# A change to a kernel

A Trainium2 kernel in Tile. Each change is traced through the code before it is run; then its result is given, and at the end why.

## The inputs

From the reference program:

~~~python
D_MODEL = 1024
BATCH = 1
SEQ = 256
DEPTH = 2
GRID_W = 64
CTX_LEN = 256
N_MIXERS = 2
NORM_EPS = 1e-6
RW_HEAD = 64
RW_HEADS = D_MODEL // RW_HEAD
DECAY_LORA = 64
AAA_LORA = 64
GATE_LORA = 128
LNX_EPS = 64e-5
DA_HEADS = 8
DA_HEAD = D_MODEL // (2 * DA_HEADS)
QBLOCK = 128
ROPE_BASE = 10000.0
ROPE_FREQS = DA_HEAD // 4
N_GROUPS = 4
EXPERTS_PER_GROUP = 8
TOP_K_IN_GROUP = 2
D_EXPERT = D_MODEL // 4
kernel_name = 'hybrid_rwkv7_diffattn_hmoe_prefix_dit'
~~~

The reference program's inputs, by name, type and shape:

~~~text
x: float32 [1, 256, 1024]
c: float32 [1, 1024]
ctx: float32 [1, 256, 1024]
c_ctx: float32 [1024]
norm1_g: float32 [2, 1024]
norm2_g: float32 [2, 1024]
w_mod: float32 [2, 1024, 6144]
b_mod: float32 [2, 6144]
rw_mu: float32 [1, 6, 1024]
rw_w_rkv: float32 [1, 3, 1024, 1024]
rw_w0: float32 [1, 2, 1024]
rw_w1: float32 [1, 2, 1024, 64]
rw_w2: float32 [1, 2, 64, 1024]
rw_a0: float32 [1, 2, 1024]
rw_a1: float32 [1, 2, 1024, 64]
rw_a2: float32 [1, 2, 64, 1024]
rw_g1: float32 [1, 1024, 128]
rw_g2: float32 [1, 128, 1024]
rw_k_k: float32 [1, 1024]
rw_k_a: float32 [1, 1024]
rw_r_k: float32 [1, 16, 64]
rw_lnx_g: float32 [1, 1024]
rw_lnx_b: float32 [1, 1024]
rw_w_o: float32 [1, 1024, 1024]
da_w_qkv: float32 [1, 1024, 3072]
da_q_norm_g: float32 [1, 64]
da_k_norm_g: float32 [1, 64]
da_lam_q1: float32 [1, 64]
da_lam_k1: float32 [1, 64]
da_lam_q2: float32 [1, 64]
da_lam_k2: float32 [1, 64]
da_subln_g: float32 [1, 128]
da_w_o: float32 [1, 1024, 1024]
moe_router_g: float32 [2, 1024, 4]
moe_router_g_b: float32 [2, 4]
moe_router_e: float32 [2, 4, 1024, 8]
moe_router_e_b: float32 [2, 4, 8]
moe_w_gate: float32 [2, 4, 8, 1024, 256]
moe_w_up: float32 [2, 4, 8, 1024, 256]
moe_w_down: float32 [2, 4, 8, 256, 1024]
~~~

## The kernel

This version passes the check below. Parts that the changes do not touch are left out, as marked.

~~~python
import math
from contextlib import ExitStack
import numpy as np
import concourse.bass as bass
import concourse.tile as tile
from concourse import mybir
F32 = mybir.dt.float32
F32R = mybir.dt.float32r
BF16 = mybir.dt.bfloat16
I32 = mybir.dt.int32
AF = mybir.ActivationFunctionType
OP = mybir.AluOpType
AX = mybir.AxisListType
PSUM = bass.MemoryType.PSUM
P = 128
# ... lines 16 to 20 left out
NCH = T // CH
# ... lines 22 to 90 left out
def _rope():
# ... lines 92 to 99 left out
    for r in range(P):
        j = r % 64
        ax, hf, f = j // 32, (j % 32) // 16, j % 16
        C[r] = cos[:, ax, f]
        S[r] = sin[:, ax, f] * (-1 if hf == 0 else 1)
# ... lines 105 to 109 left out
def _consts():
# ... lines 111 to 142 left out
    for which in range(2):
        off = 0
        out = []
        for n, v in c.items():
# ... lines 147 to 151 left out
            out.append(v)
        parts.append(np.concatenate(out, 1))
    return parts
_consts()
AT_POS = dict(
    core=[16, 22, 29, 34, 34, 39],
    next=[4, 5, 11, 15, 18],
# ... lines 159 to 201 left out
d3 v p b4*2 f5*3 b4 c3 v g4 c3 b4 f5 y3*2 c3 g4 f5 v p b4 c3*2 d3*2 f5 v p b4 c3 b4 d3 y3 b4 y3 f5 c3 d3 b4*2 p f5
c3 v d3 f5 g4 y3 g4 y3 d3 c3 g4 b5 f5 d3 c3 d3 g4 c3 g4 b5 f5 d3*2 p f5 c3*2 y3 g4*2 y3*2 t5 c4 d4 t5 f5 n3*2 g5 f5
d4 c4 f5 d4 c4 t5 y4*2 g5 b5 t5 d4 c4 d4 t5 g5 y4*2 c4*2 d4 f5 p b5*2 t5 n3 c4 b5 t5 c4 p t5 f5 c4 t5 d4 y4 n3 c4 d4
t5 p b5 f5 d4 b5 n3 y4 c4 d4 p f5*2 c4 d4 y4 b5 d4 y4 c4 d4 n3 b5 p b5 n3 g5 v g5 p b5*2 n3 g5 d4 c4 b5 d4 b5 c4 t5
b5 d4 v g5 c4 d4 b5 t5 y4*2 c4 v d4 p c4 d4*2 n3 y4 c4 y4 f6 c4 p b5 n3 b5 n3*2 g5 t5 d4 c4 d4 b5 c4 p t5*2 b5 d4 v
c4 b5 d4 y4 g5 y4 c4 p d4 g5 d4 c4 d4 b5 c4 y4*2 c4 g5 d4 c4 b5 c4 d4 p g5 b5 c4 n3*2 g5 d4 b5 f6 b5*2 y4*2 c4 b5 f6
d4 p c4 f6 d4 y4 b5 y4 v d4 f6*2 c4 b5 c4 d4 p f6 b5 c4 f6 d4 c4 b5 d4 v c4 f6*2 d4 y4 b5 y4 c4 f6 d4 p b5*2 f6 b5
c4 p d4 c4 b5 f6 d4 y4 b5 f6 p b5 g5 y4 g5 d4 c4 f6 v g5 d4 p g5 c4 b5 g5 b5 f6 d4 b5 c4 b5*2 d4 f6 v f6 d4 g5 p
g5*2 f6 v d4 g5 d4 c4 g5 f6 b5 f6 y4*2 c4 p g5*2 b5 v f6 p b5 f6 c4 b5 d4 b5 f6*3 c4 d4 y4 b5*2 y4 f6 p c4 f6 c4 v
d4*2 b6 c4*2 f6 c5 y4 f6 y4*2 t6 b6 g6 f6 c5 f6 d5 n4*2 b6 f6 d5 c5 d5 y5 g6 b6*2 p n4 d5 b6 p d5 t6 c5 d5 n4 c5*2
y5 t6 p c5 n4 d5 b6 n4 p g6 y5*2 d5 g6 c5 n4 p b6 v b6 p c5 g6 d5 b6 f6 t6 b6 d5 t6 y5 b6 y5 c5 g6 t6 d5 c5 d5 n4
f6*2 c5 d5 c5 y5 b6 y5 p d5 c5 b6 c5 n4 d5 t6 c5 p b6 d5 b6 n4 c5 b6 d5 y5*2 p t6 n4 c5 d5 b6 n4 d5*2 c5 b6 c5 y5*2
p d5 c5 b6 c5 g6 d5 v g6 c5 p g6 d5 b6 t6 g6 c5 d5 b6 y5 t6 y5 t6 c5 p d5 c5 n4*2 t6 d5 c5 b6 d5 g6 p c5 d5 f7 c5 b6
d5 v c5 b6 p d5 b6 g6 d5 b6 f7 d5 b6 d5 c5 d5 b6 f7 g6 c5 f7 b6 p d5 c5 f7*2 g6 c5 d5 y5 g6 f7 y5 v g6 p d5 f7 c5 g6
v b6 c5 d5 f7*2 c5 p b6 f7 d5 t6 b6 d5 f7 b6 t6*2 p b6 f7 b6 y5 f7 b6*2 y5 b6 y5 f7 b6 y5 d5 c5 b6 y5*2 g6 d5 c5 b6
c5 d5 f7 c5 p g6 c5 b6 v*2 d5 p c5 f7*2 b6 p f7 g6*2 c5 f7 b6 p c5 f7 y5 b6 y5 d5 y5 b6 y5 c5 d5 c5 y5 f7 d5 y5 b6*3
f7*4 b6*2 c5 g6*2 c5 d5 c5*2 d5 f7 b7 d5*2 f7 y5 g6*2 y5*2 t7 c6 g7 n5*2 c6 f7 d6 t7 b7 g7 c6 f7 y6 d6 n5 t7 c6 f7
c6*2 t7 y6*2 f7 t7 d6 t7 c6 n5 c6*2 f7 b7 n5 c6 d6 g7 y6 d6 b7 y6 d6 c6 b7 n5 c6*2 d6 b7 t7 d6 n5 c6 g7 c6 g7 b7 g7
f7 c6 b7 d6 c6 g7 n5 y6 d6 f7*2 y6 c6 d6 c6*3 y6*2 d6*2 g7 t7 c6 n5 t7 c6 d6 n5 c6 g7 d6 c6 d6 n5*2 g7 d6 t7 b7 y6*2
g7 c6 d6 c6 n5*2 d6*2 y6*2 g7*2 c6 d6 b7 c6 d6 b7 t7 c6 g7*2 d6 c6 w c6 t7*2 y6 g7 c6*2 y6 t7*2 g7 d6 c6 g7 b7 d6 c6
b7 d6 y6 d6 y6 g7 c6 d6 g7 d6 c6 d6 g7 y6 c6 y6 d6 g7 c6*2 g7 b7 c6 d6 c6 b7 y6 d6 y6 g7*2 d6 w b7 c6 d6 b7 c6 d6 b7
w c6 d6 b7 c6 d6 b7 w c6 d6 b7 d6 c6 d6 y6 b7 w c6*2 d6 b7 y6*2 b7 d6 w d6 b7 y6 b7 y6 d6 w b7 d6 y6 b7 d6 y6*2 w d6
w b7 d6 b7 w d6*2 b7 y6*2 b7 w n6*2 b7 n6 b7*2 w b7 n6 w b7 n6 b7 n6 b7 w b7 n6 b7*2 w n6 b7*3 w b7*2 n6 w b7 n6
b7*2 w n6 b7*2 w n6 w n6*2 c7 d7 w c7 d7 c7 y7 d7 w y7 d7 w c7 d7*2 c7*2 y7 w d7 c7 d7 c7 y7 w d7 c7 d7 c7 y7 w d7
c7 d7 c7*2 d7 y7 w c7 d7 c7 y7 d7 w c7 d7 c7 d7 y7 w y7*2 c7 w d7 c7*2 d7*2 y7 w c7 d7 c7 d7 y7 w c7 d7 c7 d7 y7 w
c7 d7 c7 d7 c7 d7 y7 w c7 d7 c7 d7 y7 w c7 d7 c7 d7 y7 w y7*2 c7 w d7 c7*2 d7*2 y7 w c7 d7 c7 d7 y7 w c7 d7 c7 d7 y7
w c7 d7 c7 d7 c7 d7 y7 w c7 d7 c7 d7 y7 w c7 d7 c7 d7 y7 w y7*2 c7 w d7 c7 d7 y7 w c7 d7 c7 d7 y7 w c7*2 d7*2 y7*3 w
n7*3 w n7*2 w n7 w n7 w*2 n7 w*2 n7*2 w n7*2 w n7*2 w*2
"""
def scan_order():
    for w in SCAN.split():
        n, _, m = w.partition("*")
        for _ in range(int(m or 1)):
# ... lines 235 to 241 stand in the diff
        two = [([(0, 64), (1, 64)], 0), ([(6, 64), (7, 64)], 256)]
        four = [([(2 + i, 32) for i in range(4)], 128)] + [([(8 + 4 * j + i, 32) for i in range(4)], 384 + 128 * j)
                                                          for j in range(6)]
    else:
        big = [([(2 + i, 96), (30 + i, 32)], 128 + 128 * i) for i in range(2)]
        two = [([(0, 64), (1, 64)], 0)] + [([(4 + 2 * i, 64), (5 + 2 * i, 64)], 384 + 128 * i) for i in range(5)]
        four = [([(14 + 4 * j + i, 32) for i in range(4)], 1024 + 128 * j) for j in range(4)]
    kinds = dict(A=big, P=two, Q=four)
    return [kinds[c].pop(0) for c in ORDER[layer]]
def expert_loads(layer):
    return [(r, c) for es, _ in expert_units(layer) for c in range(3) for r, _ in es]
class Ring:
    def __init__(self):
        self.got, self.todo, self.pools = {}, [], []
    def third(self, dtype=F32):
        self.pools.append(self.pools.pop(0))
        pool, tag, bufs = self.pools[-1]
        return pool.tile([P, 2048], dtype, name="ring", tag=tag, bufs=bufs)
    def more(self, n):
        while n and self.todo:
            if self.todo[0] in (None, "further"):
                return
            f, *a = self.todo.pop(0)
            f(*a)
            n -= 1
class Prog:
    def __init__(self, tc, A, out, dbg=None, stop=None):
        self.tc, self.nc, self.A, self.out = tc, tc.nc, A, out
        self.dbg = dbg or {}
        self.stop = stop
        self.consts2 = None
    def dump(self, name, ap):
        if name in self.dbg:
# ... lines 275 to 379 left out
    def rwkv(self):
        tc, nc, A = self.tc, self.nc, self.A
        with ExitStack() as es:
# ... lines 383 to 400 left out
            xp = self.es.enter_context(tc.tile_pool(name="xp", bufs=1, side="right"))
            self.open_stream(xp)
            segs = ((0, slice(0, NC_)), (1, slice(NC_, T)))
            self.out_proj(self.zs, "wo0", 0, segs, "n2_0", T, self.XP, range(NE, KT))
    def open_stream(self, pool):
        self.xp = pool
# ... lines 407 to 411 left out
    def rwkv_features(self):
# ... lines 413 to 415 left out
        with ExitStack() as es:
            fa = es.enter_context(tc.tile_pool(name="f_a", bufs=1))
            pp = es.enter_context(tc.tile_pool(name="f_ps", bufs=2, space=PSUM))
            xT = fa.tile([P, KT, T], F32, name="xT")
            nc.sync.dma_start(xT, A["xT"])
            ss = pp.tile([P, T], F32, name="ss", tag="ss", bufs=1)
# ... lines 422 to 428 left out
            self.gemv_bank(0, 0, fa, pp, fa, wb=4, tags=(("gv", 1), ("gv", 1)))
# ... lines 430 to 436 left out
            lps = [pp.tile([P, T], F32, name=f"lps{j}", tag="acc", bufs=6) for j in range(6)]
# ... lines 438 to 479 left out
    def rwkv_scan_body(self):
# ... lines 481 to 485 left out
        with ExitStack() as es:
            sb = es.enter_context(tc.tile_pool(name="s_sb", bufs=1))
            ps = es.enter_context(tc.tile_pool(name="s_ps", bufs=1, space=PSUM))
# ... lines 489 to 493 left out
            def pair(o, a, b, start, stop=True):
                for hs in HS:
                    nc.tensor.matmul(o[hs], a[hs], b[hs], start=start, stop=stop, skip_group_check=True)
# ... lines 497 to 522 left out
            def stream(todo):
                parts = [(p, j, k) for p, j in todo for k in range(KT)]
                got = []
                def fetch(n):
                    if n < len(parts):
# ... lines 528 to 532 left out
                        got.append((w, m))
# ... lines 534 to 547 left out
            def feats(p, st, first=False):
# ... lines 549 to 556 left out
                at2 = sb.tile([P, 2, T], F32, name="at", tag="at", bufs=1)
# ... lines 558 to 595 left out
                def norm(i):
# ... lines 597 to 599 left out
                    elif i == 1:
                        nc.scalar.activation(kk, s2[0], AF.Ln, bias=self.epsc[:, 1:2])
                    elif i == 2:
# ... lines 603 to 605 left out
                def bonus(i):
# ... lines 607 to 609 left out
                    elif i == 1:
                        nc.vector.scalar_tensor_tensor(s, s, self.vec("r_k", p), rkv[0], op0=OP.mult, op1=OP.mult)
                    elif i == 2:
# ... lines 613 to 711 left out
            def turns(p, st):
# ... lines 713 to 724 left out
                for z, cg in ((z, cg) for z in range(2) for cg in range(2)):
                    t = ps.tile([P, 4, P], F32, name="tp", tag="g", bufs=3)
# ... lines 727 to 758 left out
            def solve(p, st):
# ... lines 760 to 771 left out
                hf = (slice(0, 16), slice(16, 32))
                def turn(q, v):
                    o = 32 * q + 16 * v
                    nc.vector.transpose(W[:, hf[v]], n[:, o:o + 16, None, :].to_broadcast([P, 16, 2, 16]))
                def first(v):
                    nc.scalar.activation(L[:, hf[v]], W[:, hf[v]], AF.Copy, scale=qm[:, 0:1])
                def second(v):
                    nc.vector.scalar_tensor_tensor(L[:, hf[v]], W[:, hf[v]], qm[:, 1:2], L[:, hf[v]], op0=OP.mult,
# ... lines 780 to 810 left out
                tp = ps.tile([P, 16, 32], F32, name="tl", tag="sv", bufs=1)
                Q = [(slice(64 * h, 64 * h + 32), slice(64 * h + 32, 64 * h + 64)) for h in range(2)]
                for j in range(16):
                    z, c = j // 8, j % 8
                    for h, (q0, q1) in enumerate(Q):
                        nc.tensor.matmul(tp[q1, j, :], NN[q0, z, c, 32:64], Dv[q0, j, :], start=True, stop=True,
# ... lines 817 to 820 left out
                for q0, q1 in Q:
                    nc.scalar.copy(TL[q1], tp[q1])
# ... lines 823 to 829 left out
                xp = ps.tile([P, 2, NCH, 32], F32, name="xp", tag="sv", bufs=1)
                for c in range(NCH):
                    for h, (q0, q1) in enumerate(Q):
                        nc.tensor.matmul(xp[q0, 0, c, :], TL[q1, c, :], DT[q1, c, :], start=True, stop=True,
                                         tile_position=(64 * h + 32, 64 * h))
                        nc.tensor.matmul(xp[q1, 1, c, :], DT[q1, 8 + c, :], TL[q1, 8 + c, :], start=True, stop=True,
# ... lines 836 to 838 left out
                for h, (q0, q1) in enumerate(Q):
                    nc.scalar.copy(LX[q0, 0, :, 32:64], xp[q0, 0])
                    nc.scalar.copy(LX[q1, 1, :, 0:32], xp[q1, 1])
# ... lines 842 to 882 left out
                py = st["py"] = ps.tile([P, T], F32, name="py", tag="py", bufs=1)
# ... lines 884 to 895 left out
            def finish(p, st):
# ... lines 897 to 932 left out
                else:
                    self.zs.append(y)
                yield
            def partial():
# ... lines 937 to 942 left out
                def load(m):
                    w = sb.tile([P, KT, P], F32, name="wo", tag=("f2", "at")[m % 2], bufs=1)
# ... lines 945 to 950 left out
                for m in range(KT):
# ... lines 952 to 954 left out
                    o = ps.tile([P, T], F32, name="po", tag="mm", bufs=1)
# ... lines 956 to 980 left out
            for step in scan_order():
                next(gens[step], None)
# ... lines 983 to 1021 left out
    def out_proj(self, zs, wname, layer, segs, gname, TT, load_res, ks=range(KT)):
        tc, nc, A, X = self.tc, self.nc, self.A, self.X
        m2 = self.modcols(layer, 2)
        with ExitStack() as es:
# ... lines 1026 to 1028 left out
            pp = es.enter_context(tc.tile_pool(name="o_ps", bufs=2, space=PSUM))
            k0, n = ks[0], len(ks)
            ws = []
            for p in range(KT):
                w = wp.tile([P, n, P], F32, name="wo", tag="wo", bufs=KT)
                nc.sync.dma_start(w, A[wname][p, :, k0:k0 + n, :])
                ws.append(w)
# ... lines 1036 to 1039 left out
            ss = pp.tile([P, TT], F32, name="o_ss", bufs=1)
            lt = pp.tile([36, TT], F32, name="lt", bufs=1)
            lp = pp.tile([P, TT // P, 36], F32, name="lp", bufs=1)
# ... lines 1043 to 1050 left out
            for p in range(KT):
                ps = pp.tile([P, TT], F32, name="o_prj", tag="prj", bufs=3)
# ... lines 1053 to 1060 left out
                if p == 1:
                    wf = self.router_front(layer, segs, sp, pp.tile([P, 2, 36], F32, name="bsp", bufs=1), sc,
# ... lines 1063 to 1070 left out
    def attention(self):
# ... lines 1072 to 1075 left out
        ring = self.ring
        segs = ((0, slice(0, NC_)), (1, slice(NC_, T)))
        lat = slice(NC_, T)
        with ExitStack() as es:
# ... lines 1080 to 1082 left out
            with ExitStack() as es2:
                es2.enter_context(tc.manual_schedule(engines=ENGINES))
                pp = es2.enter_context(tc.tile_pool(name="a_ps", bufs=1, space=PSUM))
# ... lines 1086 to 1096 left out
                lp = pp.tile([P, 2], F32, name="lamp", tag="av")
# ... lines 1098 to 1103 left out
                LO = [self.xp.tile([P, 4, T], F32R, name="ALO", tag=f"H{i}") for i in range(2)]
# ... lines 1105 to 1136 left out
                def product(h, which):
                    c, cs = h // 2 * 3 + (0 if which else 2), slice(h % 2 * P, h % 2 * P + P)
                    n0 = 0 if which else NC_
                    ps = pp.tile([P, T - n0], F32, name="a_prj", tag="prj", bufs=2)
                    return ps, lambda k: three(ps, w_of(c, k, cs), (hi(k, slice(n0, T)), lo(k, slice(n0, T))), k)
                def value(g, i, tag, bufs):
                    ps = pp.tile([P, 2 * P], F32, name="v_prj", tag=tag, bufs=bufs)
# ... lines 1144 to 1164 left out
                def turned(h):
                    d = st[h]
                    rw, sqk, sqq = d["rw"], d["sqk"], d["sqq"]
                    s2 = pp.tile([P, T], F32, name="q_ss", tag="ss")
                    nc.tensor.matmul(s2, self.cst("blk"), sqk, start=True, stop=True)
                    qs = pp.tile([P, 2, 2], F32, name="qs", tag="av")
# ... lines 1171 to 1174 left out
                    sw = pp.tile([P, 2, NC_], F32, name="q_sw", tag="sw")
# ... lines 1176 to 1219 left out
                def core(h):
# ... lines 1221 to 1225 left out
                    def scores(qt):
                        s = d["s"] = pp.tile([P, 2, T], F32, name="scp", tag="sc")
# ... lines 1228 to 1245 left out
                    def flip(qt):
                        tp = pp.tile([P, 4, P], F32, name="atp", tag="atp")
                        for kt in range(4):
                            nc.tensor.transpose(tp[:, kt, :], es[qt, 0][:, kt * P:(kt + 1) * P], ident)
                        nc.scalar.copy(AT[:, qt], tp)
# ... lines 1251 to 1265 left out
                    av = pp.tile([P, 2, P], F32, name="av", tag="av")
# ... lines 1267 to 1281 left out
                    zp = pp.tile([P, 2, P], F32, name="zp", tag="av")
# ... lines 1283 to 1289 left out
                def at(*gens):
                    for i in range(40):
                        for g, pos in gens:
                            for _ in range(pos.count(i)):
                                next(g, None)
# ... lines 1295 to 1304 left out
                def out_steps():
                    for hs in (range(5), (5,), (6,), (7,)):
                        for c, h in ((c, h) for c in range(4) for h in hs):
                            if h == 0:
                                ops[c] = pp.tile([P, 2, NC_], F32, name="o_prj", tag=("prj", "prj", "sw", "ss")[c],
# ... lines 1310 to 1318 left out
                ss = pp.tile([P, T], F32, name="a_ss", tag="ss")
                s01 = splits([0, 1, 2])
                for k in range(KT):
# ... lines 1322 to 1325 left out
                    for _ in range(3):
                        next(s01, None)
# ... lines 1328 to 1346 left out
                ZH = self.xp.tile([P, KT, NC_], F32R, name="ZH", tag="X0")
# ... lines 1348 to 1353 left out
                for h in range(7):
                    c = cores[h]
                    gens = [(c, AP["core"])]
                    if h > 0:
                        gens.insert(0, (cores[h - 1], AP["next"]))
                    gens.append((turned(h), AP["turned"]))
                    g = h // 2
                    if h % 2 == 0:
                        gens.append((vals(g, 2), AP["val"]))
                        if h < 6:
                            gens.append((splits([3 * g + 3]), AP["splitk"]))
                            gens.append((splits([3 * g + 4]), AP["splitv"]))
                        else:
                            gens.append((splits([1], "o"), AP["splitv"]))
                    else:
                        gens.append((vals(g + 1, 0), AP["val"]))
                        gens.append((splits([3 * g + 5]), AP["splitk"]))
                        if h == 5:
                            gens.append((splits([0], "o"), AP["splitv"]))
                    gens.append((proj(h + 1), AP["proj"]))
                    at(*gens)
                op = out_steps()
                at((cores[6], AP["next7"]), (turned(7), AP["turned7"]),
# ... lines 1377 to 1383 left out
                ss = pp.tile([P, NC_], F32, name="o_ss", tag="atp")
                rt = pp.tile([P, 2, T], F32, name="rt", tag="sc")
# ... lines 1386 to 1389 left out
                for c in range(4):
                    next(op)
# ... lines 1392 to 1400 left out
                H2 = self.xp.tile([P, KT, NC_], F32, name="H2", tag="H0")
# ... lines 1402 to 1404 left out
    def open_ring(self):
        tc, nc, A = self.tc, self.nc, self.A
        pool = self.es.enter_context(tc.tile_pool(name="ring", bufs=8, side="right"))
# ... lines 1408 to 1418 left out
        ring = self.ring = Ring()
        ring.pools = [(pool, "ring", 8)] * 8
# ... lines 1421 to 1426 left out
        ring.todo = experts(0, STATIC[0]) + ["further"]
        for g in range(4):
            for i, c in enumerate((4 + g, 8 + g, g)):
                ring.todo.append((load, ("q", 3 * g + i), A["wqkv"][c]))
                if 3 * g + i == 3:
                    ring.todo.append(None)
        ring.todo += [(load, ("o", c), A["wo1"][c]) for c in range(4)] + experts(1, STATIC[1]) + ["further"]
        if self.stop == "attn0":
            ring.todo = ring.todo[7:]
        ring.more(8)
    def moe(self, layer, TT):
        tc, nc, A = self.tc, self.nc, self.A
        NT = TT // P
        shapes = expert_units(layer)
        C0, cap = P * len(shapes), 128
        X, h2 = self.X, self.h2
        ident = self.cst("ident")
        ring = self.ring
        third, more = ring.third, ring.more
        wrt, brt = self.wrt[:, layer], self.brt[:, layer]
        with ExitStack() as es:
            mp = es.enter_context(tc.tile_pool(name=f"m{layer}", bufs=1))
            pp = es.enter_context(tc.tile_pool(name=f"m{layer}p", bufs=1, space=PSUM))
            rp_ = es.enter_context(tc.tile_pool(name=f"m{layer}r", bufs=1))
            xp = es.enter_context(tc.tile_pool(name=f"m{layer}x", bufs=1))
            manual = tc.manual_schedule(engines=ENGINES)
            manual.__enter__()
            def st(name, *shape):
                return rp_.tile([P] + list(shape), F32, name=name)
            def bc(t, n):
                return t[:, :, None].to_broadcast([P, NT, n])
            if layer == 0:
                HI, LO = (mp.tile([P, NT, 4, 256], F32R, name=n) for n in ("HI", "LO"))
            else:
# ... lines 1461 to 1472 stand in the diff
                tp = tp.rearrange("p (a c) -> p a c", a=2)
                nc.scalar.copy(HI[:, i, o], tp)
                lows.append(lambda: nc.vector.tensor_tensor(LO[:, i, o], tp, HI[:, i, o].bitcast(F32), OP.subtract))
            def low(n):
                for _ in range(n):
                    lows.pop(0)()
# ... lines 1479 to 1485 stand in the diff
            for n, (i, hf) in enumerate(early[:7]):
                if n in (0, NT):
                    warm(rp[:, 0:4].rearrange("p a b -> p (a b)"), WARM[layer][n > 0])
                rows(i, hf)
            warm(rp[:, 0:4].rearrange("p a b -> p (a b)"), WARM[layer][2])
            lg = self.lg[:, 0:NT]
            def first_max(vals, mx, rc, n, name):
                eq = st(name + "q", NT, n)
                nc.vector.tensor_tensor(eq, vals, bc(mx, n), OP.is_ge)
                nc.vector.tensor_tensor(eq, eq, self.cst(rc)[:, None, :].to_broadcast([P, NT, n]), OP.mult)
                m = st(name + "m", NT)
                nc.vector.tensor_reduce(m, eq, AX.X, OP.max)
                oh = st(name + "o", NT, n)
                nc.vector.tensor_tensor(oh, eq, bc(m, n), OP.is_equal)
                return oh
            gl = lg[:, :, 0:4]
            gm = st("gm", NT)
            nc.vector.tensor_reduce(gm, gl, AX.X, OP.max)
            ohg = first_max(gl, gm, "r4", 4, "c")
            te = st("te", NT, 4, 8)
            nc.vector.tensor_tensor(te, lg[:, :, 4:36].rearrange("p n (g e) -> p n g e", e=8),
                                    ohg[:, :, :, None].to_broadcast([P, NT, 4, 8]), OP.mult)
            el = st("el", NT, 8)
            nc.vector.tensor_reduce(el, te.rearrange("p n g e -> p n e g"), AX.X, OP.add)
            m1 = st("m1", NT)
            nc.vector.tensor_reduce(m1, el, AX.X, OP.max)
            oh1 = first_max(el, m1, "r8", 8, "a")
            el2 = st("el2", NT, 8)
            nc.vector.scalar_tensor_tensor(el2, oh1, -1e30, el, op0=OP.mult, op1=OP.add)
            m2 = st("m2", NT)
            nc.vector.tensor_reduce(m2, el2, AX.X, OP.max)
            oh2 = first_max(el2, m2, "r8", 8, "b")
            Ms = []
            for j, oh in enumerate((oh1, oh2)):
                m = st(f"M{j}", NT, 4, 8)
                nc.vector.tensor_tensor(m, ohg[:, :, :, None].to_broadcast([P, NT, 4, 8]),
                                        oh[:, :, None, :].to_broadcast([P, NT, 4, 8]), OP.mult)
                Ms.append(m.rearrange("p n g e -> p n (g e)"))
            M = rp_.tile([P, NT, 32], F32R, name="M")
            nc.vector.tensor_tensor(M, Ms[0], Ms[1], OP.add)
            rp, cn = rp[:, 0:NT], rp[:, NT]
            for i in range(NT):
                for j in range(i + 1):
                    nc.tensor.matmul(rp[:, i, :], trR[:, int(j < i)], M[:, j, :], start=(j == 0), stop=(j == i))
            for i in range(NT):
                nc.tensor.matmul(cn, trR[:, 1], M[:, i, :], start=(i == 0), stop=(i == NT - 1))
            low(2)
            for i, hf in early[7:]:
                rows(i, hf)
            rk = st("rk", NT, 32)
            nc.vector.scalar_tensor_tensor(rk, rp, 1.0, M.bitcast(F32), op0=OP.add, op1=OP.mult)
            nc.vector.tensor_scalar(rk, rk, 1.0, None, op0=OP.subtract)
            rank = st("rank", NT, 32)
            nc.scalar.copy(rank, rp)
            cnt = st("cntr", 32)
            nc.scalar.copy(cnt, cn)
            def by_count():
                nonlocal rkp, base, erow, ids
# ... lines 1544 to 1550 stand in the diff
                nc.vector.tensor_reduce(pos, cmp, AX.X, OP.add)
                nc.vector.tensor_tensor(own[0:32], pos[0:32], ident[0:32, 0:32], OP.mult)
                poc = st("poc", 1)
                nc.vector.tensor_reduce(poc[0:32], own[0:32], AX.X, OP.add)
                nc.vector.tensor_scalar(perm[0:32], self.cst("iota")[0:32, 0:32], poc[0:32], None, op0=OP.is_equal)
                rt = pp.tile([32, TT], F32, name="rt", tag="y", bufs=3)
                for i in range(NT):
                    nc.tensor.transpose(rt[:, i * P:(i + 1) * P], rk[:, i, :], ident)
                rts = xp.tile([32, TT], F32, name="rts", tag="OT", bufs=2)
                nc.scalar.copy(rts, rt)
                yield
                pr = pp.tile([P, NT, 32], F32, name="pr", tag="y", bufs=3)
                ip = pp.tile([1, 32], F32, name="ip", tag="y", bufs=3)
                nc.tensor.matmul(ip, self.cst("pidx")[0:32], perm[0:32], start=True, stop=True)
                ids = rp_.tile([1, 32], I32, name="ids")
                nc.vector.tensor_copy(ids, ip)
                for i in range(NT):
                    nc.tensor.matmul(pr[:, i, :], rts[:, i * P:(i + 1) * P], perm[0:32], start=True, stop=True)
                rkp = st("rkp", NT, 32)
                nc.scalar.copy(rkp, pr)
                i = ring.todo.index("further")
                ring.todo[i:i + 1] = [(load_dyn, r, c) for r, c in expert_loads(layer) if r >= STATIC[layer]]
                more(2)
                yield
                shift = st("shift", 32)
                base = st("base", 32)
                def steps(to, *terms):
                    for (s_, f), prev in zip(terms, [None] + [to] * len(terms)):
                        if prev is None:
                            nc.vector.tensor_scalar(to, s_, f[0], f[1], op0=OP.mult, op1=OP.add)
                        else:
                            nc.vector.scalar_tensor_tensor(to, s_, f, prev, op0=OP.mult, op1=OP.add)
                at_ = (2, 4, 14, 30) if layer == 0 else (2, 6, 8)
                sst = xp.tile([P, 4, 32], F32, name="sst", tag="OT", bufs=2)
# ... lines 1585 to 1588 left out
                if layer == 0:
# ... lines 1590 to 1592 left out
                    steps(base, (s2, (-3.0, -64.0)), (s4, 7.0), (s14, 13.0), (s30, -131.0))
                else:
# ... lines 1595 to 1597 left out
                    steps(base, (s2, (1.0, -64.0)), (s6, -5.0), (s8, 7.0))
                nc.vector.tensor_tensor(slope, slope, pos, OP.mult)
                nc.vector.tensor_tensor(base, base, slope, OP.add)
# ... lines 1601 to 1603 left out
            def onehots(n):
                g, h = divmod(n + 1, 2)
                if h == 0 or n == 0:
                    OHs[g] = xp.tile([P, NT, 256], F32R, name="OH", tag="OH", bufs=2)
                    XGs[g] = xp.tile([P, KT, 256], F32, name="XG", tag="XG", bufs=2)
# ... lines 1609 to 1611 left out
                at = h * P
                for part in parts:
                    (r0, w), nj = part[0], len(part)
                    o = OHs[g][:, :, at:at + nj * w].rearrange("p n (e c) -> p n e c", c=w)
                    at += nj * w
                    for i in range(NT):
                        nc.vector.tensor_tensor(o[:, i], self.cst("iota")[:, None, 0:w].to_broadcast([P, nj, w]),
                                                of[:, i, r0:r0 + nj, None].to_broadcast([P, nj, w]), OP.is_equal)
            def gather(g, k):
                if k % 2 == 0:
                    gps[0] = pp.tile([P, 2, 256], F32, name="gp", tag="ht" if g == 0 and k % 4 else "xg", bufs=1)
                    if g + k == 0:
                        warm(gps[0][:, 0, 0:P], WARM[layer][3])
# ... lines 1625 to 1630 left out
                                         stop=(n == 2 * NT - 1))
                        n += 1
                if k % 2:
                    nc.scalar.copy(XGs[g][:, k - 1:k + 1, c], gp[:, :, c])
            class Unit:
                pass
            def unit(n):
                u = Unit()
                u.n, u.po = n, {}
                es_, u.base = shapes[n]
                u.ne, u.w_ = len(es_), min(w for _, w in es_)
                of = [r for r, w in es_ for _ in range(w // u.w_)]
                u.nj = len(of)
                u.PW = slice(0, P)
                u.w = lambda j, c: ring.got[layer, of[j], c]
                XG, h = XGs[(n + 1) // 2], (n + 1) % 2 * P
                u.xg = lambda k, j: XG[:, k, h + j * u.w_:h + (j + 1) * u.w_]
                return u
            def up(u, k):
                if k == 0:
                    u.pg = pp.tile([P, 512], F32, name="pg", tag="gu", bufs=1)
                for j in range(u.nj):
                    nc.tensor.matmul(u.pg[u.w_ * j:u.w_ * (j + 1), :], u.xg(k, j), u.w(j, k // 4)[:, k % 4 * 512:k % 4 * 512 + 512],
                                     start=(k == 0), stop=(k == 7))
            def act(u):
                PW = u.PW
                u.hs = xp.tile([P, 256], F32, name="hs", tag="hs", bufs=2)
                nc.scalar.activation(u.hs[PW], u.pg[PW, 0:256], AF.Silu)
                nc.vector.tensor_tensor(u.hs[PW], u.hs[PW], u.pg[PW, 256:512], OP.mult)
            def turn(u):
                PW = u.PW
                ht = pp.tile([P, 2, P], F32, name="ht", tag="ht", bufs=1)
                for f in range(2):
                    nc.tensor.transpose(ht[:, f, PW], u.hs[PW, f * P:(f + 1) * P], ident[PW, PW])
# ... lines 1665 to 1675 stand in the diff
                        nc.tensor.matmul(u.po[n][js, :], u.HT[:, f, js], u.w(j, 2)[:, f * 1024 + n * 512:f * 1024 + n * 512 + 512], start=(f == 0),
                                         stop=(f == 1))
                PW = u.PW
                nc.scalar.activation(u.OB[PW, 0, n, :], u.po[n][PW, :], AF.Copy, scale=u.gate[PW])
                nc.vector.scalar_tensor_tensor(u.OB[PW, 1, n, :], u.po[n][PW, :], u.gate[PW],
                                               u.OB[PW, 0, n, :].bitcast(F32), op0=OP.mult, op1=OP.subtract)
            def places(u):
                sid = xp.tile([P, 1], F32, name="sid", tag="sid", bufs=2)
                nc.vector.tensor_scalar(sid, self.cst("pidx"), u.base if u.n is None else float(u.base), None, op0=OP.add)
                gs = xp.tile([P, 2], F32, name="gs", tag="gs", bufs=2)
                OT = xp.tile([P, TT], F32R, name="OT", tag="OT", bufs=2)
                for j in range(2):
                    at = xp.tile([P, TT], F32, name="at", tag="at", bufs=1)
                    nc.vector.scalar_tensor_tensor(at, SB[:, j, :], sid, WB[:, j, :], op0=OP.is_equal,
                                                   op1=OP.mult, accum_out=gs[:, j:j + 1])
                u.gate = xp.tile([P, 1], F32, name="gate", tag="gate", bufs=2)
                nc.vector.tensor_tensor(u.gate, gs[:, 0:1], gs[:, 1:2], OP.add)
                nc.vector.tensor_scalar(OT, SB[:, 0, :], sid, None, op0=OP.is_equal)
                nc.vector.scalar_tensor_tensor(OT, SB[:, 1, :], sid, OT.bitcast(F32), op0=OP.is_equal, op1=OP.add)
                u.OT = OT
            m5 = self.modcols(layer, 5)
            segs = ((0, slice(0, NC_)), (1, slice(NC_, 2 * NC_))) if TT == T else ((1, slice(0, NC_)),)
            def join(k, y):
                for s, cs in segs:
                    nc.vector.scalar_tensor_tensor(X[s][:, k, :], y[:, cs], m5[:, k, s:s + 1], X[s][:, k, :],
                                                   op0=OP.mult, op1=OP.add)
            def scatter(k, *us):
                yp = pp.tile([P, TT], F32, name="yp", tag="y", bufs=3)
                for i, (u, h) in enumerate((u, h) for u in us for h in range(2)):
                    PW = u.PW
                    nc.tensor.matmul(yp, u.OB[PW, h].rearrange("p n d -> p (n d)")[:, k * P:(k + 1) * P], u.OT[PW],
                                     start=(i == 0), stop=(i == 2 * len(us) - 1))
                n = us[0].n
                if n is None or n >= len(shapes) - 2:
                    join(k, yp)
                elif n == 0:
# ... lines 1712 to 1716 left out
            def rest_of_router():
                nonlocal SB, WB, erow, nun, cb, sos
                ge = st("ge", NT, 4)
                nc.vector.tensor_tensor(ge, gl, bc(gm, 4), OP.subtract)
                nc.scalar.activation(ge, ge, AF.Exp)
                e2 = st("e2", NT)
                nc.vector.tensor_tensor(e2, m2, m1, OP.subtract)
                nc.scalar.activation(e2, e2, AF.Exp)
                gz = st("gz", NT)
                nc.vector.tensor_reduce(gz, ge, AX.X, OP.add)
                dn = st("dn", NT)
                nc.vector.tensor_scalar(dn, e2, 1.0, None, op0=OP.add)
                nc.vector.tensor_tensor(dn, dn, gz, OP.mult)
                w12 = st("w12", 2, NT)
                nc.vector.reciprocal(w12[:, 0, :], dn)
                nc.vector.tensor_tensor(w12[:, 1, :], w12[:, 0, :], e2, OP.mult)
                yield
                own = base
                sl = st("sl", NT, 32)
                nc.vector.tensor_tensor(sl, rank, own[:, None, :].to_broadcast([P, NT, 32]), OP.add)
                ov = xp.tile([P, NT, 32], F32, name="ov", tag="at", bufs=1)
                nc.vector.tensor_scalar(ov, rank, float(cap), 65536.0, op0=OP.is_ge, op1=OP.mult)
                nc.vector.tensor_tensor(ov, ov, sl, OP.add)
                own_s = []
                for j in range(2):
                    t = st(f"ms{j}", NT, 32)
                    nc.vector.tensor_tensor(t, Ms[j], ov, OP.mult)
                    so = st(f"so{j}", NT)
                    nc.vector.tensor_reduce(so, t, AX.X, OP.add)
                    own_s.append(so)
                yield
                SB = rp_.tile([P, 2, TT], F32, name="SB")
                WB = rp_.tile([P, 2, TT], F32, name="WB")
                for to, j, of in ((SB, 0, own_s[0]), (SB, 1, own_s[1]), (WB, 0, w12[:, 0, :]), (WB, 1, w12[:, 1, :])):
# ... lines 1751 to 1783 stand in the diff
                    so = st(f"sf{j}", NT)
                    nc.vector.tensor_reduce(so, ov, AX.X, OP.add)
                    sos.append(so)
                yield
                ep = pp.tile([1, P], F32, name="ep", tag="y", bufs=3)
                nc.tensor.matmul(ep, EUc, ident, start=True, stop=True)
                erow = rp_.tile([1, P], I32, name="erow")
                nc.vector.tensor_copy(erow, ep)
                nun = rp_.tile([1, 1], I32, name="nun")
                nc.vector.tensor_copy(nun, PI[0:1, 31, NI - 1:NI])
                cb = st("cb", 1)
                yield
            def spread(to, j, of):
                bp = pp.tile([P, TT], F32, name="bp", tag="y", bufs=3)
                for i in range(NT):
                    nc.tensor.transpose(bp[:, i * P:(i + 1) * P], of[:, i:i + 1].to_broadcast([P, P]), ident)
                nc.scalar.copy(to[:, j, :], bp)
# ... lines 1801 to 1807 stand in the diff
                u.w = lambda j, c: ws[c]
                u.ws = ws
                XG = xp.tile([P, KT, n], F32, name="XGU", tag="XG", bufs=2)
                u.xg = lambda k, j: XG[:, k, :]
                def pick():
                    oh = []
                    for j in range(2):
                        d = xp.tile([P, NT], F32, name="ud", tag="ud", bufs=2)
                        nc.vector.tensor_scalar(d, sos[j], base, None, op0=OP.subtract)
                        o = xp.tile([P, NT, n], F32, name="uo", tag="hs", bufs=2)
                        nc.vector.tensor_tensor(o, self.cst("iota")[:, None, 0:n].to_broadcast([P, NT, n]),
                                                d[:, :, None].to_broadcast([P, NT, n]), OP.is_equal)
                        oh.append(o)
                    uh = xp.tile([P, NT, n], F32R, name="uh", tag="OH", bufs=2)
                    nc.vector.tensor_tensor(uh, oh[0], oh[1], OP.add)
                    for k in range(KT):
                        gp = pp.tile([P, n], F32, name="gpu", tag="xg", bufs=1)
                        m = 0
                        for i in range(NT):
                            for h in (HI, LO):
                                nc.tensor.matmul(gp, h[:, i, k // 2, k % 2 * P:k % 2 * P + P], uh[:, i, :], start=(m == 0),
                                                 stop=(m == 2 * NT - 1))
                                m += 1
                        nc.scalar.copy(XG[:, k, :], gp)
                u.pick = pick
                return u
            regs = {}
            def load_dyn(r, c):
                if r not in regs:
                    regs[r] = nc.sync.value_load(ids[0:1, r:r + 1], min_val=0, max_val=31)
                fetch(regs[r], c, ring.got, (layer, r, c))
            def fetch(reg, c, got, key):
                got[key] = third()
                nc.sync.dma_start(got[key], A["wexp"][layer, bass.ds(reg, 1)].rearrange("o p f -> (o p) f")
                                  [:, c * 2048:(c + 1) * 2048])
            N = len(shapes)
            onehots(0)
            low(len(lows))
            bn = by_count()
            rr = rest_of_router()
            last = None
            for s in range(N):
                cur = unit(s) if s else None
                if s == 0:
                    next(bn, None)
                    for k in range(KT):
                        gather(0, k)
                        if k == (5 if layer == 0 else 6):
                            next(bn, None)
                    cur = unit(0)
                for k in range(KT):
                    up(cur, k)
                    if k % 4 == 3:
                        more(cur.ne)
                    if s == 0 and k == 0:
                        next(bn, None)
                        onehots(1)
# ... lines 1865 to 1872 stand in the diff
                        for n in (s + 2, s + 3):
                            if n < N:
                                onehots(n)
                act(cur)
                if s == 0:
                    for k in range(KT):
                        if k < 4:
                            next(rr)
                        if k == 3:
                            places(cur)
                        gather(1, k)
                        if k == 3:
                            turn(cur)
                else:
                    g, h = divmod(s + 3, 2)
                    side = [lambda k=k: gather(g, k) for k in range(h * 4, h * 4 + 4)] if 2 * g - 1 < N else []
                    for k in range(KT):
                        scatter(k, last)
                        if k in (0, 1, 4, 5) and side:
                            side.pop(0)()
                        if k == 3:
                            turn(cur)
                for n in range(2):
                    down(cur, n)
                more(cur.ne)
                last = cur
            for k in range(KT):
                scatter(k, last)
                if layer == 1:
                    nc.sync.dma_start(self.out[:, k, :], X[1][:, k, :])
            manual.__exit__(None, None, None)
            nc.vector.memset(cb, float(C0))
            ecur = rp_.tile([1, P], I32, name="ecur")
            esh = rp_.tile([1, P], I32, name="esh")
# ... lines 1907 to 1943 left out
~~~

## The check

Each version is built for the chip and then run in the instruction-level simulator with its race detector on. The run must end, and the outputs must be finite and agree with the reference within bounds. A version can fail by a data race, a semaphore race, a deadlock, NaN or inf, wrong values, a read of memory that it has not written, or a refusal by the build. The simulator fills memory that was never written with NaN and refuses most reads of bytes that still belong to an earlier tile. Tile gives a tile its slot at its first write; tiles of one tag take their slots in the order in which the code first writes them, while other ready work may be reordered; a deadlock over slots is found when the kernel is built. The race detector takes semaphore waits and drains, with what follows from them, as order. Queue order serves between TensorE's matmuls and transposes, except in the row-tile case below; on another engine it does not order a compute instruction's write after an earlier compute instruction's read, whatever the distance. It also counts as data races, when nothing orders them, two engines on one PSUM bank and 32-partition quadrant, reads included; two matmuls from different row tiles of one tiling mode into one bank and quadrant; and two Pool instructions in which different Q7 cores both read or both write the same 16 partitions, the cores being counted from each operand's start partition. A wait on an engine's compute instruction covers its earlier compute instructions. Most reads of SBUF or PSUM bytes last written under another tensor's name are refused, padding included.

## Change 1, to the kernel above

~~~diff
--- before.py
+++ after.py
@@ -235,7 +235,7 @@
             yield n
 ORDER = ("PAPQPQPQAPQP", "PQQQQQQQP")
 AHEAD = 1
-WARM = ([4, 4, 0, 8], [4, 6, 0, 0])
+WARM = ([4, 4, 0, 8], [4, 8, 2, 3])
 def expert_units(layer):
     if layer == 1:
         big = []
@@ -1461,12 +1461,7 @@
                 HI, LO = (self.xp.tile([P, NT, 4, 256], F32R, name=n, tag=t) for n, t in (("HI", "X0"), ("LO", "H1")))
             def rows(i, hf):
                 tag = ("gu", "y", "xg", "ht", "po", "po", "y", "gu")[hf * NT + i]
-                if tag != "po":
-                    tp = pp.tile([P, 512], F32, name="htp", tag=tag, bufs=3 if tag == "y" else 1)
-                else:
-                    if not pos_:
-                        pos_.append(pp.tile([P, 2, 512], F32, name="htp", tag="po", bufs=1))
-                    tp = pos_[0][:, (hf * NT + i) % 2, :]
+                tp = pp.tile([P, 512], F32, name="htp", tag=tag, bufs={"y": 3, "po": 2}.get(tag, 1))
                 for k in range(4):
                     nc.tensor.transpose(tp[:, k * P:(k + 1) * P], h2(hf * 4 + k)[:, i * P:(i + 1) * P], ident)
                 o = slice(hf * 2, hf * 2 + 2)
@@ -1479,7 +1474,7 @@
             def warm(ps, n):
                 for _ in range(n):
                     nc.tensor.matmul(ps, self.cst("ones"), self.cst("ones"), start=True, stop=True, skip_group_check=True)
-            lows, pos_ = [], []
+            lows = []
             trR = self.trR
             early = [(i, hf) for hf in range(2) for i in range(NT)]
             rp = pp.tile([P, 5, 32], F32, name="rp", tag="y", bufs=3)
@@ -1544,7 +1539,7 @@
                 bcs = xp.tile([P, 3, 32], F32, name="bcs", tag="at", bufs=1)
                 key, own, perm = (bcs[:, i] for i in range(3))
                 nc.vector.scalar_tensor_tensor(key, cnt, 32.0, brt[:, 36:68], op0=OP.mult, op1=OP.add)
-                cmp = xp.tile([P, 32, 32], F32, name="cmp", tag="OB", bufs=2)
+                cmp = xp.tile([P, 32, 32], F32, name="cmp", tag="OB", bufs=1)
                 nc.vector.tensor_tensor(cmp, key[:, None, :].to_broadcast([P, 32, 32]),
                                         key[:, :, None].to_broadcast([P, 32, 32]), OP.is_gt)
                 pos = st("pos", 32)
@@ -1665,11 +1660,9 @@
                 u.HT = xp.tile([P, 2, P], F32, name="HT", tag="HT", bufs=1)
                 nc.scalar.copy(u.HT[:, :, PW], ht[:, :, PW])
             def down(u, n):
+                u.po[n] = pp.tile([P, 512], F32, name="po", tag="po", bufs=2)
                 if n == 0:
-                    po = pp.tile([P, 2, 512], F32, name="po", tag="po", bufs=1)
-                    u.po = [po[:, i, :] for i in range(2)]
-                if n == 0:
-                    u.OB = xp.tile([P, 2, 2, 512], F32R, name="OB", tag="OB", bufs=2)
+                    u.OB = xp.tile([P, 2, 2, 512], F32R, name="OB", tag="OB", bufs=1)
                 for f in range(2):
                     for j in range(u.nj):
                         js = slice(u.w_ * j, u.w_ * (j + 1))
@@ -1751,33 +1744,38 @@
                     spread(to, j, of)
                     yield
                 NI = 8 if layer == 0 else 4
-                B = xp.tile([P, 32, NI], F32, name="B", tag="hs", bufs=2)
+                B = st("B", 32, NI)
                 thr = self.cst("thr")[:, cap // 64 - 1:cap // 64 - 1 + NI]
                 nc.vector.tensor_tensor(B, cnt[:, :, None].to_broadcast([P, 32, NI]),
                                         thr[:, None, :].to_broadcast([P, 32, NI]), OP.is_gt)
-                one = xp.tile([P, 32 * NI], F32, name="one", tag="hs", bufs=2)
+                one = st("one", 32 * NI)
                 nc.vector.memset(one, 1.0)
+                yield
                 PI = st("PI", 32, NI)
                 nc.vector.tensor_tensor_scan(PI.rearrange("p e i -> p (e i)"), one, B.rearrange("p e i -> p (e i)"), 0.0,
                                              OP.mult, OP.add)
                 nc.vector.tensor_tensor(B, B, self.cst("iota")[:, 0:32][:, :, None].to_broadcast([P, 32, NI]), OP.mult)
+                yield
                 pid1 = st("pid1", 1)
                 nc.vector.tensor_scalar(pid1, self.cst("pidx"), 1.0, None, op0=OP.add)
                 EUc = st("EUc", 1)
                 nc.vector.scalar_tensor_tensor(one, PI.rearrange("p e i -> p (e i)"), pid1,
                                                B.rearrange("p e i -> p (e i)"), op0=OP.is_equal, op1=OP.mult)
                 nc.vector.tensor_reduce(EUc, one, AX.X, OP.add)
+                yield
                 DO = st("DO", 32, NI)
                 nc.vector.tensor_tensor(DO[:, :, 1:], PI[:, :, 1:], PI[:, :, 0:NI - 1], OP.subtract)
                 nc.vector.tensor_scalar(DO[:, :, 1:], DO[:, :, 1:], 64.0, -64.0, op0=OP.mult, op1=OP.add)
                 nc.vector.tensor_scalar(DO[:, :, 0], PI[:, :, 0], 64.0, float(C0 - cap - 64), op0=OP.mult, op1=OP.add)
                 nc.vector.tensor_tensor(DO[:, :, 0], DO[:, :, 0], own, OP.subtract)
                 yield
-                ov = xp.tile([P, NT, 32], F32, name="ov", tag="at", bufs=1)
+                ov = st("ov2", NT, 32)
                 for i in range(1, NI + 1):
                     nc.vector.scalar_tensor_tensor(ov, rank, float(cap + 64 * (i - 1)),
                                                    DO[:, None, :, i - 1].to_broadcast([P, NT, 32]), op0=OP.is_ge, op1=OP.mult)
                     nc.vector.tensor_tensor(sl, sl, ov, OP.add)
+                    if i % 2 == 0:
+                        yield
                 sos = []
                 for j in range(2):
                     nc.vector.tensor_tensor(ov, Ms[j], sl, OP.mult)
@@ -1801,7 +1799,7 @@
             SB = WB = sos = erow = nun = cb = rkp = base = ids = None
             def beyond(base):
                 u = Unit()
-                u.nj, u.n, u.base, u.w_ = 1, None, base, 64
+                u.nj, u.n, u.base, u.w_, u.po = 1, None, base, 64, {}
                 n = 64
                 u.PW = slice(0, n)
                 ws = {}
@@ -1865,8 +1863,8 @@
                         onehots(2)
                     elif s == 0 and k in (2, 3):
                         next(rr)
-                    elif s == 2 and k in (2, 5) or s == 3 and k == 3:
-                        next(rr)
+                    elif s > 1 and k in (3, 6):
+                        next(rr, None)
                     elif s and k == 1:
                         places(cur)
                     if s % 2 and k == 4:
~~~

### Trace

1. The diff by hunk.
 - `WARM`: layer 1 goes from [4, 6, 0, 0] to [4, 8, 2, 3]; it touches `rp` (tag "y") and `gps[0]` (tag "xg").
 - `rows`: the "po" staging becomes separate [P, 512] tiles with bufs=2 instead of one [P, 2, 512] tile.
 - `lows, pos_` loses `pos_`.
 - `cmp`: tag "OB" drops to bufs=1.
 - `down`: one "po" tile per `n`, bufs=2; `OB` bufs=1.
 - `rest_of_router`: `B`, `one` and the second `ov` move from tags "hs" and "at" into `rp_`, with new yields.
 - `beyond` gets `u.po = {}`.
 - Main loop: `next(rr, None)` at `s > 1 and k in (3, 6)`.

2. WARM. The third count, 2, calls `warm(rp[:, 0:4]..., 2)` after the `rows` loop. It writes [128, 128] fp32 (512 B) of a 640 B tile. Could it spoil ranks? The rank matmuls into `rp[:, i, :]` begin with `start=(j == 0)` and `cn` with `start=(i == 0)`, after M and later on TensorE. By the Trainium skill's PSUM page, a first_mm matmul clears the written bits and overwrites, so the ones product does not survive. For layer 1, `rp[:, 0:2]` and `rp[:, 2]` are read, and all three are rewritten. Nothing reads `rp` between the warms.

3. The fourth count, 3: `g + k == 0` picks tag "xg" because `k % 4` is 0, and warms columns 0:128 of a 2 KiB tile, as layer 0 does with 8. The gather's printed tail stops a group at n == 2*NT-1; its `start` expression is in left-out lines 1625 to 1630. Layer 0 takes the same body with nonzero warms and gives right values, and the body has no visible layer test. Operands are the same fp32 `ones` constant.

4. PSUM totals. Tags: gu 1, y 3, xg 1, ht 1, po 2 slots of 2 KiB. That is 8 banks; before, po was one slot of two banks, also 8. No growth.

5. Rows in layer 0 (NT=4). Indices 0..7 take gu, y, xg, ht, po, po, y, gu. The first seven run before routing: po is used twice and has two slots; y holds `rp`, index 1 and index 6, three slots. Index 7 needs gu back. `low(2)` precedes it and pops index 0 (gu) and index 1 (y), so the gu tile has its last read ahead. The po tiles of indices 4 and 5 get their vector reads in `low(len(lows))`, before the first `down`. Closed. Layer 1 (NT=2) uses only indices 0..3 and never po. Each lambda keeps its call's own `tp`. No remaining printed line names `pos_`.

6. `down`. For n=0, the matmuls write `u.po[0][js, :]`, ScalarE reads it into `OB[.., 0, 0, :]`, and VectorE reads it with OB. For n=1 the second slot is used. The next unit's po[0] waits for both reads of the earlier one, which stand earlier in every queue. Each matmul output fits one bank. ScalarE and VectorE read the same bank, and the vector op also reads `OB[PW, 0, n, :]`, which ScalarE's instruction writes, so a data dependency orders them. `u.po` exists in both constructors: `u.n, u.po = n, {}` and the five-name assignment with five values.

7. OB with one slot: does unit s+1 need the slot while unit s still has readers issued later? First trip: `cmp` (4096 B) is written and reduced into `pos` in the first `next(bn, None)`, before any `down`. Unit 0's OB is first written in `down(cur, 0)`. At s=1, all eight `scatter(k, last)` read OB(0), and only then `down(cur, 0)` has ScalarE write OB(1). Middle s=5: the same. Last: OB(N-1) is written after the scatters of N-2, then read by the closing scatters. No later-written reader holds the slot, so there is no cycle; the cost is overlap only.

8. The variadic `scatter(k, *us)` could take two units in the code after the main loop, which would hold two OBs. Those calls lie in left-out lines 1907 to 1943; every printed call passes `last` alone.

9. Yields of `rr`. Calls needed: w12 1, own_s 2, four spreads 3 to 6, memset 7, B product 8, EUc 9, DO 10. For NI=8 the loop yields at i=2, 4, 6, 8: 11 to 14; sos 15, cb 16. For NI=4: 11 and 12, sos 13, cb 14.

10. Calls given. s=0: k in (2, 3) gives 2, then k<4 gives 4: 6, with all spreads done before `places(cur)` at k == 3. Then two per s from 2: layer 0 with N=12 gives 20, layer 1 with N=9 gives 14. Totals are 26 against 16 and 20 against 14. So `sos`, `erow`, `nun` and `cb` are all set before `nc.vector.memset(cb, ...)`, and the None default absorbs the excess. In the elif chain, k=1 still reaches `places` for s > 1, since 1 is not in (3, 6).

11. Tiles held over yields. Between calls 7 and 9, `act` of another unit may take "hs", and between calls 11 and 14, `places` takes "at" with bufs=1. Would that cycle? `B`, `one` and `ov2` are now in `rp_` under their own names, so neither tag is held. `ep` takes "y", is read by `tensor_copy` in the same step, and the yp tiles were consumed earlier.

12. First writes under the new names. `B` is written by is_gt before the scan; `one` by memset before the scan, then rewritten whole as an output; `ov2` is written whole in each loop trip before `tensor_tensor(sl, sl, ov)`. `sl` is read for own_s at call 2, before the updates. `PI`, `DO` and `rank` are complete when read. The names do not collide with `bq`, `bm`, `bo` or `el2`. All are VectorE fp32 SBUF operands, as before.

13. Space. Layer 0 adds 1024 + 1024 + 512 = 2560 B and frees 8192 B by dropping one OB slot; layer 1 adds 1280 B against 8192 B. The total shrinks.

14. Weighing. The riskiest new access is ScalarE's write of the only OB slot in `down(cur, 0)`; it is closed by `scatter(k, last)` standing wholly before it. The held router tiles are closed by their move to `st`. The unseen tail after the main loop leaves some doubt. The forecast is a pass.

Verdict before the run: it passes the check (chance of passing: 86 in 100).

### Result

The version passed the check. It also gave the right result on a Trainium2 chip.

## Why change 1 passed

A near version deadlocked:

~~~text
DeadlockException: Deadlock detected!
Tile hs_8228 (needed by I-8229, InstActivation from kernel.py::1653) is waiting for a slot of tag 'hs' (without tag= or offset=, a tile's tag is its name) of pool 'm0x' (bufs=2); all of that tag's slots are held by B_8209, one_8211.
Tile yp_8261 (needed by I-8262, InstMatmult from kernel.py::1699) is waiting for a slot of tag 'y' of pool 'm0p' (bufs=3); all of that tag's slots are held by yp_8231, yp_8244, yp_8257.
[cut]
~~~

From that version to this one:

~~~diff
--- before.py
+++ after.py
@@ -1540,5 +1540,5 @@
                 key, own, perm = (bcs[:, i] for i in range(3))
                 nc.vector.scalar_tensor_tensor(key, cnt, 32.0, brt[:, 36:68], op0=OP.mult, op1=OP.add)
-                cmp = xp.tile([P, 32, 32], F32, name="cmp", tag="OB", bufs=2)
+                cmp = xp.tile([P, 32, 32], F32, name="cmp", tag="OB", bufs=1)
                 nc.vector.tensor_tensor(cmp, key[:, None, :].to_broadcast([P, 32, 32]),
                                         key[:, :, None].to_broadcast([P, 32, 32]), OP.is_gt)
@@ -1663,5 +1663,5 @@
                 u.po[n] = pp.tile([P, 512], F32, name="po", tag="po", bufs=2)
                 if n == 0:
-                    u.OB = xp.tile([P, 2, 2, 512], F32R, name="OB", tag="OB", bufs=2)
+                    u.OB = xp.tile([P, 2, 2, 512], F32R, name="OB", tag="OB", bufs=1)
                 for f in range(2):
                     for j in range(u.nj):
@@ -1745,9 +1745,9 @@
                     yield
                 NI = 8 if layer == 0 else 4
-                B = xp.tile([P, 32, NI], F32, name="B", tag="hs", bufs=2)
+                B = st("B", 32, NI)
                 thr = self.cst("thr")[:, cap // 64 - 1:cap // 64 - 1 + NI]
                 nc.vector.tensor_tensor(B, cnt[:, :, None].to_broadcast([P, 32, NI]),
                                         thr[:, None, :].to_broadcast([P, 32, NI]), OP.is_gt)
-                one = xp.tile([P, 32 * NI], F32, name="one", tag="hs", bufs=2)
+                one = st("one", 32 * NI)
                 nc.vector.memset(one, 1.0)
                 yield
@@ -1770,5 +1770,5 @@
                 nc.vector.tensor_tensor(DO[:, :, 0], DO[:, :, 0], own, OP.subtract)
                 yield
-                ov = xp.tile([P, NT, 32], F32, name="ov", tag="at", bufs=1)
+                ov = st("ov2", NT, 32)
                 for i in range(1, NI + 1):
                     nc.vector.scalar_tensor_tensor(ov, rank, float(cap + 64 * (i - 1)),
~~~

The weakest place is the pair of new `yield`s, after `nc.vector.memset(one, 1.0)` and after the product into `B`. The calls of `rr` fall two per unit from s=2. Call 7, at s=2 k=3, first writes `B` and `one`; their last reads stand in call 9, at s=3 k=3. Call 8 still falls in s=2, at k=6; `act(cur)` of s=2 lies between calls 8 and 9 and first writes a new `hs`.

The near version kept `B` and `one` on tag "hs" with bufs=2. Its message names exactly that: `hs_8228`, needed by an InstActivation, waits while `B_8209` and `one_8211` hold both slots. Those reads come behind `act`'s VectorE multiply in code order, which `tc.manual_schedule(engines=ENGINES)` keeps, so neither can go first. The waiting `yp_8261` is likely a consequence, since its slots are freed by reads behind the same stall.

Here `B = st("B", 32, NI)` and `one = st("one", 32 * NI)` take slots of their own. The kernel before the change kept both on "hs" safely, because no `yield` stood between their first write and last read.

`ov2` avoids a like cycle: old `ov` would hold the single "at" slot from call 11 (s=4) to the `sos` reads (s=6 in layer 0), across `places` at s=5. The slot rule, a slot taken at first write, comes from the check's text; that `B_8209` and `one_8211` still held theirs comes from the message.

The trace in hindsight. The forecast was right. Step 11 decided it, together with the call counts of steps 9 and 10: 16 needed against 26 given, 14 against 20, which recount correctly. Step 11 names the `hs` conflict that the near version's message confirms, though step 14 ranks the single `OB` slot as the riskier place. Step 3 leaned on the left-out start of the gather, and step 8 left open whether the tail scatters two units at once; the pass settles both for this version in the simulator, and the chip run gave the right result. Step 11's remark that the `yp` tiles were consumed earlier also passes over left-out lines of `scatter`.

To carry over. When a `yield` is put inside a generator that runs between other work, check each tile live across it: if its tag is shared, count whether the work in between must first write that tag while all its slots are held.
